# A change to a kernel

A Trainium2 kernel in raw Bass. Each change is traced through the code before it is run; then its result is given, and at the end why.

## The inputs

From the reference program:

~~~python
D_MODEL = 1024
BATCH = 1
SEQ = 256
DEPTH = 2
N_MIXERS = 2
N_RWKV_LAYERS = (DEPTH + 1) // 2
N_GMLP_LAYERS = DEPTH // 2
N_MEM = 256
RWKV_HEAD = 64
RWKV_HEADS = D_MODEL // RWKV_HEAD
LORA_DECAY = 64
LORA_AAA = 64
LORA_GATE = 160
GN_EPS = 64e-5
GMLP_CHUNK = 128
GMLP_WIDTH = 2 * D_MODEL
GMLP_GROUP_DIM = 128
GMLP_GROUPS = GMLP_WIDTH // GMLP_GROUP_DIM
XATTN_HEADS = 4
XATTN_HEAD_DIM = D_MODEL // XATTN_HEADS
D_FF = 2816
RMS_EPS = 1e-6
N_A_LAYERS = DEPTH // 2
N_B_LAYERS = DEPTH - N_A_LAYERS
A_HEADS = 8
A_KEY_DIM = 128
A_VAL_DIM = D_MODEL // A_HEADS
A_FORGET_DIM = A_HEADS * A_KEY_DIM
A_VAL_WIDTH = A_HEADS * A_VAL_DIM
A_IN_WIDTH = 2 * A_FORGET_DIM + 2 * A_VAL_WIDTH
A_CHUNK = 64
B_WINDOWS = (128, 512, 2048)
B_DILATIONS = (1, 4, 16)
B_GROUPS = 3
B_HEADS = 16
B_HEAD_DIM = D_MODEL // B_HEADS
B_QKV_WIDTH = B_GROUPS * B_HEADS * B_HEAD_DIM
B_BLOCK = 128
NUM_BUCKETS = 32
MAX_DISTANCE = 2048
EPS = 1e-6
_drawn_inputs = setup_inputs
def setup_inputs(seed=0):
    out = dict(first_inputs(seed))
    for name, value in second_inputs(seed + 1).items():
        if name != "x":
            out[name + "_2"] = value
    return out
def setup_inputs(seed=0):
    import zlib
    import numpy as np
    out = dict(_drawn_inputs(seed))
    spreads = {}
    factors = {'mem_norm': 4.624,
     'xattn_norm': 7.285,
     'rwkv_w1': 3.633,
     'rwkv_w2': 3.595,
     'rwkv_k_k': 2.846,
     'rwkv_ln_b': 6.795,
     'gmlp_v_norm': 5.664,
     'k_gain_2': 4.108,
     'b_q_gain_2': 3.857}
    for name, (base, spread) in spreads.items():
        noise = np.random.default_rng([zlib.crc32(name.encode()), seed]).standard_normal(out[name].shape)
        drawn = base * np.exp(spread * noise) if base else spread * noise
        out[name] = __import__('jax').numpy.asarray(drawn.astype(out[name].dtype))
    for name, factor in factors.items():
        out[name] = (out[name] * factor).astype(out[name].dtype)
    return out
~~~

## The kernel

This version passes the check below. Parts that the changes do not touch are left out, as marked.

~~~python
from contextlib import ExitStack
import math
import numpy as np
import concourse.bass as bass
from concourse import mybir
F32 = mybir.dt.float32
F32R = mybir.dt.float32r
I32 = mybir.dt.int32
ALU = mybir.AluOpType
ACT = mybir.ActivationFunctionType
AX = mybir.AxisListType
P = 128
T = 256
D = 1024
NC = D // P
F = 2816
FC = F // P
RING = 4
ENTRY_BANKS = (6, 7)
WIDE = FC // 2
EPS = 1e-6
KB = 1024
class Steps:
# ... lines 24 to 29 left out
    def wait(self, eng, label):
        eng.wait_ge(self.sem, self.counts.get(label, 1))
# ... lines 32 to 38 left out
    at, out = 0, {}
# ... lines 40 to 51 left out
COL, N_COLS = pack_columns(VECTORS)
LORA_W, LORA_A, LORA_G = 64, 64, 160
CHUNK = 64
HEAD = 64
GROUPS = 3
WINDOWS, DILATIONS = (128, 512, 2048), (1, 4, 16)
BUCKETS, MAX_DISTANCE = 32, 2048
REACH = 3 * P
NEG = -1e30
def square_masks():
# ... lines 62 to 65 left out
    for lv in range(6):
        b = 1 << lv
        m[f"pair{lv}"] = (r // (2 * b) == c // (2 * b)) & (r % (2 * b) < b) & (c % (2 * b) >= b)
# ... lines 69 to 79 left out
MASKS = ["identity", "ones", "head_ones", "strict", "incl", "causal"] + [f"pair{lv}" for lv in range(7)] + ["pair0_lower", "reset"]
# ... lines 81 to 94 left out
def plan(blocks):
    st = []
    for b in blocks:
        if b.startswith("ffn"):
            st.append(Stage(f"ffn_in{b[3]}", 2 * FC, 1, 8))
            st.append(Stage(f"ffn_out{b[3]}", NC, 2, WIDE))
        elif b == "mem":
            st.append(Stage("mem_kv", 2 * NC, 1, 8))
        elif b == "rwkv":
            st.extend(Stage(f"rwkv_{x}", NC, 1, 8) for x in "rkv")
            if "mem" in blocks:
                st.append(Stage("mem_kv", 2 * NC, 1, 8))
            st.append(Stage("rwkv_o", NC, 1, 8))
        elif b.startswith("xattn"):
            st.extend(Stage(f"{b}_{x}", NC, 1, 8) for x in "qo")
        elif b == "gmlp":
            st.append(Stage("gmlp_uv", 4 * NC, 1, 8))
            st.append(Stage("gmlp_o", NC, 2, 8))
        elif b == "hgrn":
            st.extend(Stage(f"hgrn_{x}", NC, 1, 8) for x in "qfigo")
        elif b == "dil":
            st.extend(Stage(f"dil_{x}{g}", NC, 1, 8) for x in "kqv" for g in range(GROUPS))
            st.append(Stage("dil_o", NC, 1, 8))
    seen, out = set(), []
    for s in st:
        if s.name not in seen:
            seen.add(s.name)
            out.append(s)
    base, row = 0, {8: 0, WIDE: 0}
# ... lines 124 to 127 left out
    for s, nxt in zip(out, out[1:] + [None]):
        s.ahead = nxt.width if nxt else 0
    return out, base, row
BLOCKS = ["ffn0", "rwkv", "mem", "xattn0", "ffn1", "ffn2", "gmlp", "xattn1", "ffn3", "final",
          "ffn4", "hgrn", "ffn5", "ffn6", "dil", "ffn7"]
GAIN_OF = {"ffn0": "ffn1_norm0", "rwkv": "mix_norm0", "xattn0": "xattn_norm0", "ffn1": "ffn2_norm0",
# ... lines 134 to 139 stand in the diff
        assert stage.iters == 2
        body(0, stage.width)
        between()
        body(1, stage.ahead)
        return
    full = stage.iters if stage.ahead == stage.width else stage.iters - 1
    if full > 1:
        with eng.Fori(start, full) as i:
# ... lines 148 to 154 left out
class Resources:
    def __init__(self, nc, ctx, io, counts):
        self.nc, self.io = nc, io
        def sb(name, shape, dt=F32):
            return ctx.enter_context(nc.sbuf_tensor(name, shape, dt))
        def sem(name):
            return ctx.enter_context(nc.semaphore(name))
        self.raw = sb("raw", [P, RING, WIDE * P])
        self.hi = sb("hi", [P, RING, WIDE * P], F32R)
        self.lo = sb("lo", [P, RING, WIDE * P], F32R)
        self.X = sb("X", [P, NC, T])
        self.R = sb("R", [P, T])
        self.STD = sb("STD", [P, T])
        self.SQSUM = sb("SQSUM", [P, T])
        self.SQ = sb("SQ", [P, 2, T])
        self.vec = sb("vec", [P, N_COLS])
        self.cols = sb("cols", [P, ONE_HOT + 15])
        self.masks = sb("masks", [P, len(MASKS), P])
# ... lines 173 to 180 stand in the diff
        self.memv = self.at("memv", 24 * KB, [P, 2, D])
        self.Kh = self.at("Kh", 16 * KB, [P, NC, T], F32R)
        self.Kl = self.at("Kl", 24 * KB, [P, NC, T], F32R)
        self.RKV = self.at("RKV", 84 * KB, [P, T])
        self.gate = self.at("gate", 32 * KB, [P, 2, T])
        self.sgate = self.at("sgate", 34 * KB, [P, 2, T])
# ... lines 187 to 194 stand in the diff
        self.hi_ready = sem("hi_ready")
        self.lo_ready = sem("lo_ready")
        self.slab_used = sem("slab_used")
        self.banks_freed = sem("banks_freed")
        self.h_hi, self.h_lo = sem("h_hi_ready"), sem("h_lo_ready")
# ... lines 200 to 215 left out
        self.out_stored = sem("out_stored")
        self.pe_done = Steps(sem("mixer_products"), counts.setdefault("mixer_products", {}))
        self.act_done = Steps(sem("mixer_activations"), counts.setdefault("mixer_activations", {}))
        self.dve_done = Steps(sem("mixer_vectors"), counts.setdefault("mixer_vectors", {}))
        self.pool_done = Steps(sem("mixer_pool"), counts.setdefault("mixer_pool", {}))
# ... lines 221 to 226 stand in the diff
        i = MASKS.index(name)
        return self.masks[:, i, :] if n == 1 else self.masks[:, i:i + n, :]
    def v1(self, name, c):
        return self.vec[:, COL[name] + c:COL[name] + c + 1]
    def col(self, i):
        return self.cols[:, i:i + 1]
class Shared:
# ... lines 234 to 240 left out
    def act_hi(self, act, s, q, width, turn):
# ... lines 242 to 247 left out
        act.activation(k.hi[:, q, :w], k.raw[:, q, :w], ACT.Copy).then_inc(k.hi_ready, 1)
    def dve_lo(self, dve, s, q, width):
# ... lines 250 to 254 left out
        dve.tensor_tensor(k.lo[:, q, :w], k.raw[:, q, :w], k.hi[:, q, :w].bitcast(F32),
                          ALU.subtract).then_inc(k.lo_ready, 1)
    def sp_stage(self, sp, st):
        k = self.k
        src, w = (k.io["w8"], 8 * P) if st.width == 8 else (k.io["w11"], WIDE * P)
        def body(i, shift):
            for q in range(RING):
# ... lines 262 to 264 left out
                sp.dma_start(k.raw[:, q, :w], src[bass.ds(st.row + shift + RING * i + q, 1), :, :].rearrange(
# ... lines 266 to 289 left out
        for kc in chunks:
# ... lines 291 to 304 left out
    def keys_hi(self, act, c):
        k = self.k
        act.activation(k.Kh[:, c, :], k.X[:, c, :], ACT.Copy, scale=k.v1("kv_norm", c)).then_inc(k.kv_hi, 1)
    def keys_lo(self, dve, c):
        k = self.k
        dve.wait_ge(k.kv_hi, c + 1)
        dve.scalar_tensor_tensor(k.Kl[:, c, :], k.X[:, c, :], k.v1("kv_norm", c), k.Kh[:, c, :].bitcast(F32),
                                 ALU.mult, ALU.subtract).then_inc(k.kv_lo, 1)
    def act_stage(self, act, st, follow=None, between=None, split_first=False):
# ... lines 314 to 322 left out
    def pe_stage(self, pe, st, moving, ready, between=None, after_first=None, rest=False, chunks_first=False, pair=False, entry=False):
# ... lines 324 to 342 left out
        def body(i, skip=0, parted=False):
            for q in range(skip, RING):
                s, kg = st.base + RING * i + q, q % st.per_tile
                pe.wait_ge(k.lo_ready, s + 1)
                if kg == 0:
                    pe.wait_ge(k.banks_freed, s + 1)
                out = k.bank[q - kg][:, :T]
                for kc in range(st.width):
                    if q < st.per_tile:
                        ready(kg, kc)
                    xh, xl = moving(kg, kc)
                    wh, wl = (w[:, q, kc * P:(kc + 1) * P] for w in (k.hi, k.lo))
                    first, last = kg == kc == 0, kg == st.per_tile - 1 and kc == st.width - 1
# ... lines 356 to 386 left out
        elif rest:
            with pe.Fori(1, st.iters) as i:
                body(i)
        elif entry:
# ... lines 391 to 394 left out
            self.norm(pe, "pe")
            self.pe_slab(pe, st.base + 3, k.bank[3], h, chunks=range(NC // 2, NC), first=False, spare=RING)
            for q, b in enumerate(ENTRY_BANKS):
# ... lines 398 to 401 left out
        elif after_first:
            first_pair(after_first)
            if pair:
                return
            body(0, 2, parted=True)
            with pe.Fori(1, st.iters) as i:
                body(i)
        else:
# ... lines 410 to 425 stand in the diff
        if scaled:
            dve.wait_ge(k.rstd_ready, self.norm_n["dve"])
        def body(i, ahead):
            for q in range(RING):
                s = st.base + RING * i + q
# ... lines 431 to 434 left out
                    ins = dve.tensor_tensor(dest(i, q), k.bank[q][:, :T], k.R[:], ALU.mult)
                else:
                    ins = dve.tensor_copy(dest(i, q), k.bank[q][:, :T])
                ins.then_inc(k.banks_freed, 1)
                self.dve_lo(dve, s + RING, q, ahead)
# ... lines 440 to 451 stand in the diff
                eng.activation(k.SQ[:, c % 2, :], src[:, c, :], ACT.Square).then_inc(k.sq_ready, 1)
# ... lines 453 to 460 stand in the diff
                    if self.norm_n["dve"]:
                        eng.wait_ge(k.ss_ready, self.norm_n["dve"])
                    ins = eng.tensor_copy(k.SQSUM[:], k.SQ[:, 0, :])
                else:
                    eng.wait_ge(k.sq_added, nq)
                    ins = eng.tensor_tensor(k.SQSUM[:], k.SQSUM[:], k.SQ[:, c % 2, :], ALU.add)
                ins.then_inc(k.sq_added, 1)
    def prep_all(self, eng, e, src, gain, split=True, square=True, wait=None):
        for c in range(NC):
            self.prep(eng, e, src, gain, c, split, square, wait)
# ... lines 471 to 474 left out
    def act_resid(self, act, st, gain, keys=False):
        k, split = self.k, gain not in UNSPLIT
        for c in range(NC):
            if c == NC - 1 and gain == "mix_norm0":
# ... lines 479 to 482 left out
            if gain:
                self.prep(act, "act", k.X, gain, c, split,
# ... lines 485 to 487 left out
            for kg in range(st.per_tile if st.per_tile > 1 else 0):
                w = st.width if s + kg + RING < st.base + st.slabs else st.ahead
                self.act_hi(act, s + kg + RING, (s + kg) % RING, w, (s + kg) // RING + 1)
        if gain:
            self.prepped("act", split)
            if gain != "mix_norm0":
                act.preload_act_table(ACT.Sqrt)
    def dve_resid(self, dve, st, coef, gain, keys=False):
        k, split = self.k, gain not in UNSPLIT
        late = st.per_tile == 1
        def prepare(c):
            dve.wait_ge(k.banks_freed, RING + st.base + (c + 1) * st.per_tile)
            self.prep(dve, "dve", k.X, gain, c, split)
        for c in range(NC):
# ... lines 502 to 505 left out
            if gain and late and c:
                prepare(c - 1)
            if gain and (c == NC - 1 or not late):
# ... lines 509 to 511 left out
            for kg in range(st.per_tile):
                w = st.width if s + kg + RING < st.base + st.slabs else st.ahead
                self.dve_lo(dve, s + kg + RING, (s + kg) % RING, w)
        if gain:
            self.prepped("dve", split)
    def norm(self, eng, e, then=None):
        k, n = self.k, self.norm_n[e]
        if e == "pe":
            self.square_n["pe"] += NC
            if not n:
                eng.wait_ge(k.norm_constants_loaded, 16 * 2)
            eng.wait_ge(k.sq_added, self.square_n["pe"])
            eng.matmul(k.bank[4][:, :T], k.ones, k.SQSUM[:], start=True, stop=True).then_inc(k.ss_ready, 1)
        elif e == "act":
            eng.wait_ge(k.ss_ready, n + 1)
            if n:
                eng.wait_ge(k.rstd_ready, n)
            eng.activation(k.STD[:], k.bank[4][:, :T], ACT.Sqrt, bias=k.col(C_EPS), scale=1.0 / D).then_inc(k.std_ready, 1)
            if then:
                eng.preload_act_table(then)
        else:
            eng.wait_ge(k.std_ready, n + 1)
            eng.reciprocal(k.R[:], k.STD[:]).then_inc(k.rstd_ready, 1)
        self.norm_n[e] += 1
    def norm_exp(self, eng, e):
        k, n = self.k, self.norm_n[e]
        if e == "act":
            eng.wait_ge(k.ss_ready, n + 1)
            eng.activation(k.STD[:], k.bank[4][:, :T], ACT.Ln, bias=k.col(C_EPS), scale=1.0 / D).then_inc(k.std_ready, 1)
            eng.wait_ge(k.std_ready, n + 1)
            eng.activation(k.R[:], k.STD[:], ACT.Exp, scale=-0.5).then_inc(k.rstd_ready, 1)
        self.norm_n[e] += 1
class FeedForward:
    def __init__(self, sh, name, order, nxt, keys_next=False, keys_now=False):
# ... lines 546 to 562 stand in the diff
        sh.norm(act, "act", ACT.Silu)
        if self.keys_now:
            sh.keys_hi(act, NC - 1)
        def body(i, ahead, split_before=False):
            for j in range(2):
                m, s = 2 * i + j, st.base + RING * i + 2 * j
                g = FC * self.n + m
                turn = st.base // RING + i + 1
                act.wait_ge(k.gate_scaled, g + 1)
                act.wait_ge(k.a_ready, g + 1)
                act.activation(k.sgate[:, j, :], k.gate[:, j, :], ACT.Silu).then_inc(k.silu_done, 1)
                if not (split_before and j == 0):
# ... lines 575 to 581 stand in the diff
            run(act, st, body, start=1)
        else:
            run(act, st, body)
        sh.act_resid(act, self.st_out, self.next_gain, self.keys_next)
    def dve(self, dve):
        sh, k, st = self.sh, self.k, self.st_in
        sh.norm(dve, "dve")
# ... lines 589 to 592 left out
        def body(i, ahead, split_before=False, entry_banks=False):
            for j in range(2):
                m, s = 2 * i + j, st.base + RING * i + 2 * j
                g = FC * self.n + m
# ... lines 597 to 605 left out
                dve.wait_ge(k.silu_done, g + 3)
                dve.wait_ge(k.banks_freed, RING + s + 2)
                dve.wait_ge(k.al_ready, g + 1)
                dve.tensor_tensor(k.act32[:, j, :], k.sgate[:, j, :], k.up[:, j, :], ALU.mult).then_inc(k.a_ready, 1)
                if not (split_before and j == 0):
# ... lines 611 to 618 stand in the diff
            body(1, st.width, entry_banks=True)
            run(dve, st, body, start=2)
        else:
            run(dve, st, body)
        sh.dve_resid(dve, self.st_out, 0.5, self.next_gain, self.keys_next)
class Memory:
    def __init__(self, sh):
        self.sh, self.k, self.st = sh, sh.k, sh.stage["mem_kv"]
        k = sh.k
        self.M = k.at("mem_x", 88 * KB, [P, NC, T])
        self.VT = k.at("mem_vt", k.A0 + 8 * KB, [P, NC, T])
    def pe_half(self, pe, i):
        sh, k, n = self.sh, self.k, self.sh.split_n["pe"]
        s, half = i // 2, i % 2
        sh.pe_slab(pe, self.st.base + s, k.bank[s], lambda kc: (k.Hh[:, kc, :], k.Hl[:, kc, :]),
                   (lambda kc: pe.wait_ge(k.h_lo, n + kc + 1)) if s == 0 else None, chunks=range(4 * half, 4 * half + 4),
                   first=half == 0, whole=half == 1, spare=RING)
    def pe_rest(self, pe):
        sh = self.sh
        sh.split_n["pe"] += NC
        sh.pe_stage_h(pe, self.st, rest=True)
# ... lines 640 to 647 left out
    def load(self, eng, half):
        sl = slice(NC // 2 * half, NC // 2 * (half + 1))
        eng.dma_start(self.M[:, sl, :], self.k.io["mem"][:, sl, :]).then_inc(self.k.mem_loaded[half], 16)
# ... lines 651 to 658 left out
        st = self.st
        self.sh.act_hi(act, st.base + s + RING, s % RING, st.width if s + RING < st.slabs else st.ahead, (st.base + s) // RING + 1)
    def dve_slab(self, dve, s):
        sh, k, st = self.sh, self.k, self.st
        at, q = st.base + s, s % RING
# ... lines 664 to 669 left out
    def act_values(self, act):
        k = self.k
        for b in range(4):
            k.pe_done.wait(act, f"mem.vt{b}")
            src = k.bank[4 + b][:].rearrange("p (c h j) -> p c h j", c=2, h=2)
            dst = k.memv[:, :, 2 * b * P:(2 * b + 2) * P].rearrange("p h (c j) -> p c h j", c=2)
            k.act_done.done(act.activation(dst, src, ACT.Copy), f"mem.v{b}")
class CrossAttention:
    HEADS, DH = 4, 256
    def __init__(self, sh, name, nxt):
        self.sh, self.k, self.name, self.next_gain = sh, sh.k, name, nxt
        self.sq, self.so = sh.stage[f"{name}_q"], sh.stage[f"{name}_o"]
        k = sh.k
        a, n = k.A0, name
# ... lines 684 to 688 left out
        self.st = k.at(n + "st", a + 32 * KB, [P, 4, 4, 2])
    def pe(self, pe):
        sh, k, n = self.sh, self.k, self.name
        sh.pe_first_stage(pe, self.sq)
# ... lines 693 to 731 left out
        sh.pe_stage(pe, self.so, lambda kg, kc: (self.Oh[:, kc, :], self.Ol[:, kc, :]),
                    lambda kg, kc: k.dve_done.wait(pe, f"{n}.ol{kc // 2}"))
    def act(self, act):
        sh, k, n = self.sh, self.k, self.name
        sh.norm(act, "act", ACT.Exp)
        sh.act_stage(act, self.sq)
        def exponentials(h):
# ... lines 739 to 741 left out
            for half in range(2):
                ins = act.activation(self.E[:, h % 2, half, :], k.bank[4 + h % 2][:, half * T:(half + 1) * T], ACT.Exp,
                                     bias=self.st[:, h, 1, half:half + 1], scale=1.0 / 16,
# ... lines 745 to 747 left out
        for h in range(self.HEADS):
# ... lines 749 to 753 left out
            k.act_done.done(act.activation(self.ET[:, h % 2, :], k.bank[6][:], ACT.Copy), f"{n}.et{h}")
            k.pe_done.wait(act, f"{n}.o{h}")
            out = self.Oh[:, 2 * h:2 * h + 2, :].rearrange("p c t -> p (c t)")
            k.act_done.done(act.activation(out, k.bank[7][:], ACT.Copy), f"{n}.oh{h}")
        sh.act_resid(act, self.so, self.next_gain)
    def dve(self, dve):
        sh, k, n = self.sh, self.k, self.name
        sh.norm(dve, "dve")
        sh.dve_project(dve, self.sq, lambda i, q: self.Q[:, bass.ds(RING * i + q, 1), :].rearrange("p a t -> p (a t)"))
        def maximum(h):
            k.pe_done.wait(dve, f"{n}.s{h}")
            src = k.bank[4 + h % 2][:].rearrange("p (b m) -> p b m", b=2)
            k.dve_done.done(dve.tensor_reduce(self.st[:, h, 0, :], src, AX.X, ALU.max), f"{n}.max{h}")
            k.dve_done.wait(dve, f"{n}.max{h}")
            k.dve_done.done(dve.tensor_scalar(self.st[:, h, 1, :], self.st[:, h, 0, :], -1.0 / 16, None, ALU.mult), f"{n}.nmax{h}")
        def low(h):
            k.act_done.wait(dve, f"{n}.oh{h}")
            k.dve_done.done(dve.tensor_tensor(self.Ol[:, 2 * h:2 * h + 2, :].rearrange("p c t -> p (c t)"), k.bank[7][:],
                                              self.Oh[:, 2 * h:2 * h + 2, :].rearrange("p c t -> p (c t)").bitcast(F32),
                                              ALU.subtract), f"{n}.ol{h}")
# ... lines 774 to 787 left out
class GatedMlp:
    G = 16
    def __init__(self, sh, name, nxt):
        self.sh, self.k, self.next_gain = sh, sh.k, nxt
        self.uv, self.so = sh.stage["gmlp_uv"], sh.stage["gmlp_o"]
        k, a = sh.k, sh.k.A0
# ... lines 794 to 807 left out
    def pe(self, pe):
        sh, k, G = self.sh, self.k, self.G
        sh.pe_first_stage(pe, self.uv, pair=True)
        def slab(s):
            sh.pe_slab(pe, self.uv.base + s, k.bank[s % RING], lambda kc: (k.Hh[:, kc, :], k.Hl[:, kc, :]), spare=RING)
# ... lines 813 to 847 left out
        sh.pe_stage(pe, self.so, lambda kg, kc: (self.Gh[:, 8 * kg + kc, :], self.Gl[:, 8 * kg + kc, :]),
                    lambda kg, kc: k.dve_done.wait(pe, f"g.gl{(8 * kg + kc) // 2}"))
    def act(self, act):
        sh, k, st, G = self.sh, self.k, self.uv, self.G
        act.dma_start(self.WS[:], k.io["ws"]).then_inc(k.mixer_loads, 16)
        act.dma_start(self.BS[:], k.io["bs"].partition_broadcast(P)).then_inc(k.mixer_loads, 16)
        sh.norm(act, "act", ACT.Gelu_apprx_tanh)
# ... lines 855 to 865 left out
        def deviation():
            act.preload_act_table(ACT.Sqrt)
            k.pe_done.wait(act, "g.ss")
            k.act_done.done(act.activation(k.STD[:], k.bank[4][:, :T], ACT.Sqrt, bias=k.col(C_EPS), scale=1.0 / (2 * D)), "g.std")
            act.preload_act_table(ACT.Gelu_apprx_tanh)
        def turned(b):
            k.pe_done.wait(act, f"g.vt{b}")
            out = self.VT[:, 4 * b:4 * b + 4, :].rearrange("p a d -> p (a d)")
            k.act_done.done(act.activation(out, k.bank[5 + b % 2][:], ACT.Copy), f"g.vt{b}")
        def product(b):
            k.dve_done.wait(act, f"g.usv{b}")
            k.act_done.done(act.activation(self.Gh[:, 2 * b:2 * b + 2, :], self.U[:, 2 * b:2 * b + 2, :], ACT.Copy), f"g.gh{b}")
# ... lines 878 to 881 left out
        for u in range(G):
# ... lines 883 to 888 left out
            for b in self.PRODUCTS.get(u - 1, ()):
                product(b)
        for u in range(G - 1, G + 1):
            for b in self.PRODUCTS.get(u, ()):
# ... lines 893 to 895 left out
    def dve(self, dve):
        sh, k, st, G = self.sh, self.k, self.uv, self.G
        sh.norm(dve, "dve")
# ... lines 899 to 912 left out
        def scale(g):
            v = self.V[:, g, :]
            k.dve_done.done(dve.scalar_tensor_tensor(v, v, k.v1("v_norm", g), self.RV[:], ALU.mult, ALU.mult), f"g.vn{g}")
# ... lines 916 to 928 left out
        def low(b):
            k.act_done.wait(dve, f"g.gh{b}")
            k.dve_done.done(dve.tensor_tensor(self.Gl[:, 2 * b:2 * b + 2, :], self.U[:, 2 * b:2 * b + 2, :],
                                              self.Gh[:, 2 * b:2 * b + 2, :].bitcast(F32), ALU.subtract), f"g.gl{b}")
# ... lines 933 to 940 left out
        for u in range(G):
# ... lines 942 to 946 left out
            if 0 <= u - 2 < 8:
                scale(2 * (u - 2))
                scale(2 * (u - 2) + 1)
            if 0 <= u - 6 < 8:
                mixed(u - 6)
            for b in self.PRODUCTS.get(u, ()):
                product(b)
            for b in self.PRODUCTS.get(u - 1, ()):
# ... lines 955 to 957 left out
class FinalNorm:
    def __init__(self, sh, name, nxt):
        self.sh, self.k, self.next_gain = sh, sh.k, nxt
    def pe(self, pe):
        self.sh.norm(pe, "pe")
        self.sh.pe_keep_awake(pe, 13, self.k.ones)
    def act(self, act):
        k = self.k
        self.sh.norm(act, "act")
        self.sh.prep_all(act, "act", k.X, self.next_gain, wait=lambda c: act.wait_ge(k.x_scaled, c + 1))
    def dve(self, dve):
        k = self.k
        self.sh.norm(dve, "dve")
        dve.wait_ge(k.rstd_ready, self.sh.norm_n["dve"])
        for c in range(NC):
            dve.scalar_tensor_tensor(k.X[:, c, :], k.X[:, c, :], k.v1("final_norm", c), k.R[:],
# ... lines 974 to 976 left out
class Hgrn2:
    H = 8
    def __init__(self, sh, name, nxt):
        self.sh, self.k, self.next_gain = sh, sh.k, nxt
        k, a = sh.k, sh.k.A0
        def big(n, offset, dt=F32):
            return k.at("h" + n, offset, [P, NC, T], dt)
        self.Q, self.CUM, self.K, self.V, self.G = (big(n, a + 8 * KB * j) for j, n in enumerate(("Q", "CUM", "K", "V", "G")))
# ... lines 985 to 987 left out
        self.S = k.at("hS", 24 * KB, [P, 2 * self.H, P])
        self.SX = k.at("hSX", 32 * KB, [P, self.H, P])
# ... lines 990 to 992 left out
        self.scaled = [n for n, s in enumerate(self.STEPS) if s != "diagonal"]
# ... lines 994 to 997 left out
    def subtract(self, eng, done, n):
        k, s, a, i = self.k, self.STEPS[n], self.level(n), self.scaled.index(n)
        if i >= 3:
            before = self.scaled[i - 3]
            k.pe_done.wait(eng, f"h.gram{before}.{self.quarters(before) - 1}")
# ... lines 1003 to 1010 left out
        done.done(eng.tensor_tensor(out, cum, ref, ALU.subtract), f"h.d{n}")
    def gram_bank(self, n, b):
        return self.k.bank[b + 4 * (n % 2 if n else 1)]
    def pe(self, pe):
        sh, k, H = self.sh, self.k, self.H
        sh.pe_first_stage(pe, sh.stage["hgrn_q"])
        for x in "fi":
            sh.pe_stage_h(pe, sh.stage[f"hgrn_{x}"])
# ... lines 1019 to 1055 left out
        for j in range(NC):
            sh.pe_slab(pe, g + j, k.bank[j % RING], lambda kc: (k.Hh[:, kc, :], k.Hl[:, kc, :]), spare=RING)
# ... lines 1058 to 1070 left out
        for b in range(4):
            bank = k.bank[4 + b]
            k.dve_done.wait(pe, f"h.take{last}.{b}")
            for j in range(2):
                h = 2 * b + j
                v0, v1 = self.VT[:, 0, h * P:(h + 1) * P], self.VT[:, 1, h * P:(h + 1) * P]
# ... lines 1077 to 1079 left out
                ins = pe.matmul(o1, v1, self.S[:, 2 * h + 1, :], start=False, stop=True)
# ... lines 1081 to 1084 left out
        sh.pe_stage(pe, sh.stage["hgrn_o"], lambda kg, kc: (self.Oh[:, kc, :], self.Ol[:, kc, :]),
                    lambda kg, kc: k.dve_done.wait(pe, f"h.ol{kc // 2}"), chunks_first=True)
    def act(self, act):
        sh, k, H = self.sh, self.k, self.H
        d = lambda ins, label: k.act_done.done(ins, label)
        sh.norm(act, "act", ACT.Exp)
        C = self.C
        k.dve_done.wait(act, "h.lbd")
        d(act.activation(C[:, 2:4, :], C[:, 0:2, :], ACT.Exp), "h.lbe")
        st = sh.stage["hgrn_q"]
        def silu(i, q):
            act.wait_ge(k.banks_freed, RING + st.base + RING * i + q + 1)
            a = self.Q[:, bass.ds(RING * i + q, 1), :].rearrange("p a t -> p (a t)")
            act.activation(a, a, ACT.Silu).then_inc(k.proj_act, 1)
        def decays(n):
            s, a = self.STEPS[n], self.level(n)
            k.dve_done.wait(act, f"h.d{n}")
            if s == "cross":
                right, left, src = a[:, :, P:], a[:, :, :P], self.CUM[:, :, P:]
            else:
                v = a[:].rearrange("p c (n b) -> p (c n) b", b=2 << s)
                right, left, src = v[:, :, 1 << s:], v[:, :, :1 << s], v[:, :, 1 << s:]
            d(act.activation(right, src, ACT.Exp), f"h.er{n}")
            if s != 0:
                d(act.activation(left, left, ACT.Exp, scale=-1.0), f"h.el{n}")
        def log_decay(h):
            s = self.LV[1][:, h, :]
            d(act.activation(s, s, ACT.Ln, bias=C[:, 6, h:h + 1], scale=C[:, 7, h:h + 1]), f"h.lnf{h}")
        def scale_key(h):
            s = self.K[:, h, :]
            d(act.activation(s, s, ACT.Copy, scale=C[:, 7, h:h + 1]), f"h.k{h}")
# ... lines 1116 to 1118 left out
        sh.act_stage(act, st, silu, split_first=True)
# ... lines 1120 to 1122 left out
        for j in range(NC):
            split("i", j)
            if j == 0:
                d(act.activation(self.K[:], self.CUM[:], ACT.Sigmoid, scale=-1.0), "h.nsig")
# ... lines 1127 to 1135 left out
        for j in range(NC):
            split("g", j)
            if j == 1:
                for b in range(4):
                    k.pe_done.wait(act, f"h.vt{b}")
                    dst = self.VT[:, :, 2 * b * P:(2 * b + 2) * P].rearrange("p h (c j) -> p c h j", c=2)
                    d(act.activation(dst, k.bank[4 + b][:].rearrange("p (c h j) -> p c h j", c=2, h=2), ACT.Copy), f"h.vt{b}")
# ... lines 1143 to 1149 left out
        for t in range(6):
# ... lines 1151 to 1154 left out
            if 1 <= t < 5:
# ... lines 1156 to 1158 left out
                d(act.activation(r, k.bank[4 + b][:].rearrange("p (h t) -> p h t", h=2), ACT.Ln, bias=k.col(C_EPS), scale=1.0 / P),
                  f"h.oln{b}")
                k.act_done.wait(act, f"h.oln{b}")
                d(act.activation(r, r, ACT.Exp, scale=-0.5), f"h.ors{b}")
            if t >= 2:
                b = t - 2
                k.dve_done.wait(act, f"h.o32{b}")
                d(act.activation(self.Oh[:, 2 * b:2 * b + 2, :], self.Y[:, 2 * b:2 * b + 2, :], ACT.Copy), f"h.oh{b}")
        sh.act_resid(act, sh.stage["hgrn_o"], self.next_gain)
    def dve(self, dve):
        sh, k, H, C = self.sh, self.k, self.H, self.C
# ... lines 1170 to 1172 left out
        sh.norm(dve, "dve")
        l0, l1 = (k.vec[:, COL[n]:COL[n] + NC] for n in ("lb0", "lb1"))
        d(dve.tensor_tensor(C[:, 4, :], l0, l1, ALU.max), "h.lbm")
        d(dve.tensor_tensor(C[:, 0, :], l0, C[:, 4, :], ALU.subtract), "h.lb0")
        d(dve.tensor_tensor(C[:, 1, :], l1, C[:, 4, :], ALU.subtract), "h.lbd")
# ... lines 1178 to 1183 left out
        def project(x, dst):
            sh.dve_project(dve, sh.stage[f"hgrn_{x}"],
                           lambda i, q: dst[:, bass.ds(RING * i + q, 1), :].rearrange("p a t -> p (a t)"))
# ... lines 1187 to 1200 left out
        def take(n, quarters=range(4)):
            s = self.STEPS[n]
            for b in quarters:
# ... lines 1204 to 1207 left out
                else:
                    out, m = self.S[:, 4 * b:4 * b + 4, :], bcast(k.mask("identity" if s == "diagonal" else f"pair{s}"), 4)
# ... lines 1210 to 1230 left out
        for j in range(NC):
# ... lines 1232 to 1237 left out
            if j == 6:
                k.dve_done.wait(dve, f"h.cum{H - 1}.1")
                self.subtract(dve, k.dve_done, 0)
        for j in range(NC):
            slab("g", self.G, j)
            if j == 0:
                dve.wait_ge(k.proj_act, NC)
                k.act_done.wait(dve, f"h.k{H - 1}")
                multiply(0)
            if j == 1:
                self.subtract(dve, k.dve_done, 1)
# ... lines 1249 to 1254 left out
            if j == 6:
                self.subtract(dve, k.dve_done, 2)
        last = len(self.STEPS) - 1
        for n in range(2, last - 1):
            multiply(n)
            self.subtract(dve, k.dve_done, self.scaled[self.scaled.index(n) + 1])
# ... lines 1261 to 1264 left out
        for t in range(7):
            if t < 4:
# ... lines 1267 to 1270 left out
                k.dve_done.done(dve.scalar_tensor_tensor(self.Y[:, sl, :], k.bank[4 + t][:].rearrange("p (h t) -> p h t", h=2),
                                                         k.v1("a_out_gain", 0), self.G[:, sl, :], ALU.mult, ALU.mult), f"h.yg{t}")
# ... lines 1273 to 1278 left out
            if t >= 3:
# ... lines 1280 to 1282 left out
                k.dve_done.done(dve.tensor_tensor(self.Ol[:, sl, :], self.Y[:, sl, :], self.Oh[:, sl, :].bitcast(F32), ALU.subtract),
                                f"h.ol{b}")
        sh.dve_resid(dve, sh.stage["hgrn_o"], 1.0, self.next_gain)
class Dilated:
    FIRST, ORDER = (tuple((x, g) for x in order for g in range(GROUPS)) for order in ("kqv", "qkv"))
    def __init__(self, sh, name, nxt):
        self.sh, self.k, self.next_gain = sh, sh.k, nxt
        k, a = sh.k, sh.k.A0
# ... lines 1291 to 1300 left out
        self.S = k.at("dS", a + 27 * KB, [P, 2, 9, P])
        self.st = k.at("dst", a + 37 * KB, [P, 4, 2, 2])
# ... lines 1303 to 1312 left out
        self.bias = nc.dram_tensor("dil_bias", (48, REACH), F32).ap()
        self.loads = 32 + k.loads_before
        k.loads_before += 32
    def order(self, c):
        return self.ORDER if c else self.FIRST
    def slab(self, c, x, g):
        return self.base + 9 * c + self.order(c).index((x, g))
# ... lines 1320 to 1334 left out
    def sp(self, sp):
        sh, k = self.sh, self.k
        for c in range(NC):
            for x, g in self.order(c):
# ... lines 1339 to 1341 left out
    def pe(self, pe):
        sh, k = self.sh, self.k
        n = sh.split_n["pe"]
        sh.split_n["pe"] += NC
        for c in range(NC):
            for i, (x, g) in enumerate(self.order(c)):
                s = self.slab(c, x, g)
                if x == "q":
                    sh.pe_slab(pe, s, self.bank(s), lambda kc: (k.Hh[:, kc, :], k.Hl[:, kc, :]),
                               (lambda kc: pe.wait_ge(k.h_lo, n + kc + 1)) if c == g == 0 else None)
# ... lines 1352 to 1357 left out
                if c == 0 and i == 1:
                    sh.norm(pe, "pe")
# ... lines 1360 to 1381 left out
        sh.pe_slab(pe, s, k.bank[0], moving, ready, chunks=early, whole=False)
# ... lines 1383 to 1387 left out
        sh.pe_slab(pe, s, k.bank[0], moving, ready, chunks=late, first=False, whole=False)
# ... lines 1389 to 1409 left out
    def pe_values(self, pe, c):
# ... lines 1411 to 1415 left out
        first, rest = (k.bank[b] for b in self.value_banks(c))
        for half in range(2):
            for g in range(GROUPS):
                j = GROUPS * half + g
                out = first[:, j * P:(j + 1) * P] if j < 4 else rest[:, (j - 4) * P:(j - 3) * P]
# ... lines 1421 to 1450 left out
    def pe_transposes(self, pe, c, half):
# ... lines 1452 to 1456 left out
        for n, (b, j) in enumerate(places):
# ... lines 1458 to 1473 left out
    def act(self, act):
        sh, k = self.sh, self.k
# ... lines 1476 to 1478 left out
        for c in range(NC):
            for i, (x, g) in enumerate(self.order(c)):
                s = self.slab(c, x, g)
                sh.act_hi(act, s + RING, s % RING, 8, s // RING + 1)
                if c == 0 and i == 1:
                    k.pe_done.wait(act, "d.bias")
                    d(act.activation(self.BR[:], k.bank[7][:48, :REACH], ACT.Copy), "d.bias")
                    k.act_done.wait(act, "d.bias")
                    act.dma_start(self.bias, self.BR[:]).then_inc(k.mixer_stores, 16)
                    sh.norm(act, "act")
                    act.preload_act_table_set("natural_log_exp_and_others")
                    act.wait_ge(k.rstd_ready, sh.norm_n["act"])
                    d(act.activation(self.RR[:], k.R[:, ::-1], ACT.Copy), "d.rr")
# ... lines 1492 to 1525 left out
    def act_load(self, act, c):
# ... lines 1527 to 1529 left out
        for e in range(2):
            src = bass.AP(self.bias.tensor, (2 * c + e) * REACH, [[1, P], [16 * REACH, GROUPS], [1, T]])
            act.dma_start(self.B[c % 2][:, e], src).then_inc(k.pair_loaded[c % 2], 16)
# ... lines 1533 to 1538 left out
    def act_key_scales(self, act, c):
# ... lines 1540 to 1542 left out
        k.act_done.done(act.activation(self.RK[:, :2, :].rearrange("p g t -> p (g t)"), k.bank[5][:], ACT.Ln, bias=eps,
                                       scale=1.0 / HEAD), f"d.lk{c}")
        k.act_done.done(act.activation(self.RK[:, 2, :], k.bank[6][:, :T], ACT.Ln, bias=eps, scale=1.0 / HEAD), f"d.lk{c}")
        k.act_done.wait(act, f"d.lk{c}")
        k.act_done.done(act.activation(self.RK[:], self.RK[:], ACT.Exp, scale=-0.5), f"d.rk{c}")
    def act_query_scales(self, act, c):
# ... lines 1549 to 1551 left out
        k.act_done.done(act.activation(r, k.bank[7][:, :12], ACT.Ln, bias=k.col(C_EPS), scale=1.0 / HEAD), f"d.lq{c}")
        k.act_done.wait(act, f"d.lq{c}")
        k.act_done.done(act.activation(r, r, ACT.Exp, scale=-0.5), f"d.rq{c}")
    def act_values(self, act, c):
        k = self.k
        k.pe_done.wait(act, f"d.vt{c}")
        first, rest = (k.bank[b] for b in self.value_banks(c))
        flat = self.VT[:].rearrange("p h g f -> p (h g f)")
        k.act_done.done(act.activation(flat[:, :512], first[:], ACT.Copy), f"d.vt{c}")
        k.act_done.done(act.activation(flat[:, 512:], rest[:, :T], ACT.Copy), f"d.vt{c}")
# ... lines 1562 to 1568 left out
    def act_probabilities(self, act, c, half):
        k, at = self.k, self.block(half, 0, 0)
        k.pe_done.wait(act, f"d.t{c}.{half}")
        for b, n in self.turned_banks(c, half):
            k.act_done.done(act.activation(self.PT[:, at:at + n, :], k.bank[b][:, :n * P].rearrange("p (a t) -> p a t", a=n),
                                           ACT.Copy), f"d.pt{c}.{half}")
# ... lines 1575 to 1579 left out
    def act_heads(self, act, c):
        k = self.k
        k.pe_done.wait(act, f"d.o{c}.0")
        k.act_done.done(act.activation(self.out(self.Oh, c), self.turned(), ACT.Copy), f"d.oh{c}")
    def dve(self, dve):
        sh, k = self.sh, self.k
        d = lambda ins, label: k.dve_done.done(ins, label)
        kg, qg = (k.vec[:, COL[n]:COL[n] + GROUPS] for n in ("k_gain", "q_gain"))
# ... lines 1588 to 1667 left out
class Rwkv7:
# ... lines 1669 to 1674 left out
        self.sh, self.k, self.next_gain = sh, sh.k, nxt
        k = sh.k
        self.st = {x: sh.stage[f"rwkv_{x}"] for x in "rkvo"}
        def big(n, kb, dt=F32):
            return k.at("r" + n, kb * KB, [P, NC, T], dt)
        self.H, self.DX = big("H", 0), big("DX", 8)
# ... lines 1681 to 1684 left out
        self.R, self.K, self.V, self.SIG, self.A, self.G = (big(n, kb) for n, kb in
            (("R", 72), ("K", 80), ("V", 48), ("SIG", 88), ("A", 96), ("G", 56)))
# ... lines 1687 to 1725 left out
    def sp(self, sp):
        k = self.k
        for dst, src in ((self.W1[:], k.io["lora_w1"]), (self.A1[:], k.io["lora_a1"]), (self.LOWER[:], k.io["lower"]),
                         (self.G1[:, :, :P], k.io["lora_g1"][:, :, :P])):
            sp.dma_start(dst, src).then_inc(k.mixer_loads, 16)
# ... lines 1731 to 1733 left out
    def pe(self, pe):
        sh, k, st = self.sh, self.k, self.st
# ... lines 1736 to 1738 left out
        def project(x, between=None):
            hi, lo = self.split[x]
            sh.pe_stage(pe, st[x], lambda kg, kc: (hi[:, kc, :], lo[:, kc, :]),
                        lambda kg, kc: k.dve_done.wait(pe, f"r.rlo{kc}" if x == "r" else f"r.{x}lo"), between,
# ... lines 1743 to 1758 left out
        for pair in range(4):
# ... lines 1760 to 1772 left out
        for j in range(2):
            for pair in range(4):
                if not j:
                    k.act_done.wait(pe, f"r.l2{4 + pair}")
# ... lines 1777 to 1796 left out
        sh.pe_stage(pe, st["o"], lambda kg, kc: (self.Oh[:, kc, :], self.Ol[:, kc, :]),
                    lambda kg, kc: k.dve_done.wait(pe, f"r.ol{kc}"))
# ... lines 1799 to 1822 left out
        k, sh, base = self.k, self.sh, self.st["v"].base
# ... lines 1824 to 1847 left out
        k, sh, c = self.k, self.sh, NC - 1
# ... lines 1849 to 2004 left out
    def pe_after(self, pe, c):
        k, z, AR = self.k, c % 2, self.ar(c)
        AX, VT, BKT, LN, MQ = self.AX[z], self.VT[z], self.BKT[z], self.LN[z], self.MQ[z]
# ... lines 2008 to 2099 left out
    def act(self, act):
        sh, k, st = self.sh, self.k, self.st
        d = lambda ins, label: k.act_done.done(ins, label)
        load = lambda dst, src: act.dma_start(dst, src).then_inc(k.mixer_loads, 16)
# ... lines 2104 to 2107 left out
        for pair in range(4):
# ... lines 2109 to 2126 left out
        for n in range(12):
            kind, pair = ("wa"[n % 2], n // 2) if n < 8 else ("g", n - 8)
# ... lines 2129 to 2189 left out
    def act_round(self, act, n):
# ... lines 2191 to 2193 left out
        after, before, pre, post = 0 <= a < NC, 0 <= b < NC, p < NC, 0 <= o < NC
# ... lines 2195 to 2257 left out
        if before:
            k.pe_done.wait(act, f"r.t2{b}")
            src = k.bank[6][:].rearrange("p (k h f) -> p h k f", k=2, h=2)
# ... lines 2261 to 2266 left out
        sh, k, st = self.sh, self.k, self.st
# ... lines 2268 to 2498 left out
        sh, k, st = self.sh, self.k, self.st
# ... lines 2500 to 2564 left out
def make_blocks(sh, blocks):
    out, n_ffn = [], 0
    flow = [b for b in blocks if b != "mem"]
    for n, b in enumerate(flow):
        nxt = flow[n + 1] if n + 1 < len(flow) else None
        gain = "final_norm" if nxt == "final" else GAIN_OF.get(nxt)
# ... lines 2571 to 2580 left out
        sh = Shared(k, blocks)
# ... lines 2582 to 2584 left out
        sh.memory = memory
# ... lines 2586 to 2670 left out
def lay_out(a, blocks):
# ... lines 2672 to 2707 left out
    ffn = [(a["ffn1_w_in"][0], a["ffn1_w_out"][0]), (a["ffn2_w_in"][0], a["ffn2_w_out"][0]),
# ... lines 2709 to 2712 left out
    for st in plan(blocks)[0]:
# ... lines 2714 to 2737 left out
def kernel(**inputs):
# ... lines 2739 to 2742 left out
    for _ in range(2):
        nc = bacc.Bacc("TRN2", target_bir_lowering=False, num_devices=1)
        io = {n: nc.dram_tensor(f"in_{n}", x.shape, F32, kind="ExternalInput").ap() for n, x in arrays.items()}
        io["out"] = nc.dram_tensor("out_x", (P, NC, T), F32, kind="ExternalOutput").ap()
# ... lines 2747 to 2749 left out
~~~

## The check

Each version is built for the chip and then run in the instruction-level simulator with its race detector on. The run must end, and the outputs must be finite and agree with the reference within bounds. A version can fail by a data race, a semaphore race, a deadlock, NaN or inf, wrong values, a read of memory that it has not written, or a refusal by the build. The simulator fills memory that was never written with NaN and refuses most reads of bytes that still belong to an earlier tile.

## Change 1, to the kernel above

~~~diff
--- before.py
+++ after.py
@@ -134,6 +134,8 @@
            "ffn2": "ffn1_norm1", "gmlp": "mix_norm1", "xattn1": "xattn_norm1", "ffn3": "ffn2_norm1",
            "ffn4": "norm_gain00", "hgrn": "norm_gain01", "ffn5": "norm_gain02",
            "ffn6": "norm_gain10", "dil": "norm_gain11", "ffn7": "norm_gain12"}
+PHASE_H = ((64, 128), (32, 32), (0, 64), (96, 160), (64, 160), (0, 32), (32, 96), (96, 128))
+PHASE_A = ((64, 96), (0, 96), (32, 128), (64, 64), (96, 192), (32, 64), (96, 96), (0, 0))
 UNSPLIT = ("final_norm", "mix_norm0")
 def run(eng, stage, body, between=None, start=0):
     if between:
@@ -173,8 +175,8 @@
         self.sel = sb("sel", [P, NC * 16])
         self.base = -(-nc.sbuf_base // 64) * 64
         self.room = nc.sbuf_usable_end - self.base
-        self.arena = sb("arena", [P, (self.room - 128) // 4])
-        self.limit = self.room - 128
+        self.arena = sb("arena", [P, (self.room - 64) // 4])
+        self.limit = self.room
         self.Hh = self.at("Hh", 0, [P, NC, T], F32R)
         self.Hl = self.at("Hl", 8 * KB, [P, NC, T], F32R)
         self.memk = self.at("memk", 16 * KB, [P, NC, T])
@@ -187,8 +189,13 @@
         self.up = self.at("up", 36 * KB, [P, 2, T])
         self.act32 = self.at("act32", 38 * KB, [P, 2, T])
         self.A0 = 40 * KB
-        self.Ah = self.at("Ah", self.A0, [P, FC, T], F32R)
-        self.Al = self.at("Al", self.A0 + 22 * KB, [P, FC, T], F32R)
+        self.H = {None: (self.Hh, self.Hl)}
+        self.A = []
+        for n, (h, a) in enumerate(zip(PHASE_H, PHASE_A)):
+            self.H[GAIN_OF[f"ffn{n}"]] = tuple(self.at(f"H{x}{n}", 8 * KB * j + h[j], [P, NC, T], F32R)
+                                               for j, x in enumerate("hl"))
+            self.A.append(tuple(self.at(f"A{x}{n}", self.A0 + 22 * KB * j + a[j], [P, FC, T], F32R)
+                                for j, x in enumerate("hl")))
         self.bank = [ctx.enter_context(nc.psum_tensor(f"bank{b}", [P, 512], F32)) for b in range(8)]
         self.ident, self.ones, self.head_ones = self.mask("identity"), self.mask("ones"), self.mask("head_ones")
         self.landed = [sem(f"slab_landed{q}") for q in range(RING)]
@@ -221,6 +228,7 @@
         self.loads_before = 0
     def at(self, name, offset, shape, dt=F32):
         size = 4 * int(np.prod(shape[1:]))
+        offset += P * ((offset >= 16 * KB) + (offset >= 84 * KB))
         assert offset + size <= self.limit, (name, offset, size, self.limit)
         return self.nc.alloc_sbuf_tensor_at(name, shape, dt, offset=self.base + offset)
     def mask(self, name, n=1):
@@ -410,16 +418,17 @@
             body(0, parted=True)
             with pe.Fori(1, st.iters) as i:
                 body(i)
-    def pe_first_stage(self, pe, st, pair=False):
+    def pe_first_stage(self, pe, st, pair=False, gain=None):
         self.split_n["pe"] += NC
-        self.pe_stage_h(pe, st, lambda: self.norm(pe, "pe"), pair=pair)
-    def pe_entry_stage(self, pe, st):
+        self.pe_stage_h(pe, st, lambda: self.norm(pe, "pe"), pair=pair, gain=gain)
+    def pe_entry_stage(self, pe, st, gain):
         k = self.k
         self.split_n["pe"] += NC
-        self.pe_stage_h(pe, st, entry=True)
-    def pe_stage_h(self, pe, st, after_first=None, rest=False, pair=False, entry=False):
+        self.pe_stage_h(pe, st, entry=True, gain=gain)
+    def pe_stage_h(self, pe, st, after_first=None, rest=False, pair=False, entry=False, gain=None):
         k, n = self.k, self.split_n["pe"] - NC
-        self.pe_stage(pe, st, lambda kg, kc: (k.Hh[:, kc, :], k.Hl[:, kc, :]),
+        Hh, Hl = k.H[gain]
+        self.pe_stage(pe, st, lambda kg, kc: (Hh[:, kc, :], Hl[:, kc, :]),
                       lambda kg, kc: pe.wait_ge(k.h_lo, n + kc + 1), after_first=after_first, rest=rest, pair=pair, entry=entry)
     def dve_project(self, dve, st, dest, scaled=True, before=None, between=None):
         k = self.k
@@ -440,12 +449,13 @@
         run(dve, st, body, between)
     def prep(self, eng, e, src, gain, c, split=True, square=True, wait=None):
         k = self.k
+        Hh, Hl = k.H.get(gain, k.H[None])
         ns, nq = self.split_n[e] + c, self.square_n[e] + c
         if e == "act":
             if wait:
                 wait(c)
             if split:
-                eng.activation(k.Hh[:, c, :], src[:, c, :], ACT.Copy, scale=k.v1(gain, c)).then_inc(k.h_hi, 1)
+                eng.activation(Hh[:, c, :], src[:, c, :], ACT.Copy, scale=k.v1(gain, c)).then_inc(k.h_hi, 1)
             if square:
                 if nq >= 2:
                     eng.wait_ge(k.sq_added, nq - 1)
@@ -453,8 +463,8 @@
         else:
             if split:
                 eng.wait_ge(k.h_hi, ns + 1)
-                eng.scalar_tensor_tensor(k.Hl[:, c, :], src[:, c, :], k.v1(gain, c),
-                                         k.Hh[:, c, :].bitcast(F32), ALU.mult, ALU.subtract).then_inc(k.h_lo, 1)
+                eng.scalar_tensor_tensor(Hl[:, c, :], src[:, c, :], k.v1(gain, c),
+                                         Hh[:, c, :].bitcast(F32), ALU.mult, ALU.subtract).then_inc(k.h_lo, 1)
             if square:
                 eng.wait_ge(k.sq_ready, nq + 1)
                 if c == 0:
@@ -546,17 +556,19 @@
         self.sh, self.k, self.n, self.next_gain = sh, sh.k, order, nxt
         self.keys_next, self.keys_now = keys_next, keys_now
         self.st_in, self.st_out = sh.stage[f"ffn_in{name[3]}"], sh.stage[f"ffn_out{name[3]}"]
+        self.gain = GAIN_OF[name]
+        self.Ah, self.Al = self.k.A[order]
     def pe(self, pe):
         sh, k = self.sh, self.k
         if self.n == 0:
             pe.wait_ge(k.x_loaded[0], 16)
             sh.pe_keep_awake(pe, 5, k.X[:, 0, :P], k.X[:, 1, :])
-            sh.pe_entry_stage(pe, self.st_in)
+            sh.pe_entry_stage(pe, self.st_in, self.gain)
         else:
-            sh.pe_first_stage(pe, self.st_in)
+            sh.pe_first_stage(pe, self.st_in, gain=self.gain)
         done = 2 + FC * self.n
         sh.pe_stage(pe, self.st_out,
-                    lambda kg, kc: (k.Ah[:, kg * WIDE + kc, :], k.Al[:, kg * WIDE + kc, :]),
+                    lambda kg, kc: (self.Ah[:, kg * WIDE + kc, :], self.Al[:, kg * WIDE + kc, :]),
                     lambda kg, kc: pe.wait_ge(k.al_ready, done + WIDE * kg + kc + 1))
     def act(self, act):
         sh, k, st = self.sh, self.k, self.st_in
@@ -575,7 +587,7 @@
                     sh.act_hi(act, s + RING, 2 * j, ahead, turn)
                     sh.act_hi(act, s + 1 + RING, 2 * j + 1, ahead, turn)
                 act.wait_ge(k.a_ready, g + 3)
-                act.activation(k.Ah[:, bass.ds(m, 1), :].rearrange("p a t -> p (a t)"), k.act32[:, j, :],
+                act.activation(self.Ah[:, bass.ds(m, 1), :].rearrange("p a t -> p (a t)"), k.act32[:, j, :],
                                ACT.Copy).then_inc(k.ah_ready, 1)
         if self.n == 0:
             body(0, st.width, split_before=True)
@@ -611,8 +623,8 @@
                     sh.dve_lo(dve, s + 1 + RING, 2 * j + 1, ahead)
                 dve.wait_ge(k.ah_ready, g + 1)
                 dve.wait_ge(k.a_ready, g + 3)
-                dve.tensor_tensor(k.Al[:, bass.ds(m, 1), :].rearrange("p a t -> p (a t)"), k.act32[:, j, :],
-                                  k.Ah[:, bass.ds(m, 1), :].rearrange("p a t -> p (a t)").bitcast(F32),
+                dve.tensor_tensor(self.Al[:, bass.ds(m, 1), :].rearrange("p a t -> p (a t)"), k.act32[:, j, :],
+                                  self.Ah[:, bass.ds(m, 1), :].rearrange("p a t -> p (a t)").bitcast(F32),
                                   ALU.subtract).then_inc(k.al_ready, 1)
         if self.n == 0:
             body(0, st.width, split_before=True)
~~~

### Trace

1. The hunks, in order.
- `PHASE_H` and `PHASE_A`: eight pairs of byte phases.
- Arena: `(self.room - 64) // 4` words, and `limit = self.room` (both used `room - 128`).
- `k.H`: a pair H0..H7 for each ffn gain, and `H[None]` for the old pair. `k.A`: eight Ah/Al pairs replace `Ah`/`Al`.
- `at()`: adds 128 bytes for offsets from 16 KiB, and 128 more from 84 KiB.
- `pe_first_stage`, `pe_entry_stage`, `pe_stage_h`: take a gain and choose the moving pair by it.
- `prep`: writes the pair found by gain.
- `FeedForward`: sets `self.gain` and `self.Ah`/`self.Al`; its PE, ACT and DVE uses follow.
- No semaphore, PSUM bank or count changes, and no shape but the arena's.

2. Do hi and lo of one H pair overlap? Hi n is [h0, 8192+h0) and lo n starts at 8192+h1. The pairs (64,128), (32,32), (0,64), (96,160), (64,160), (0,32), (32,96), (96,128) all have h0 <= h1. Hi and lo are disjoint, touching exactly for n=1.

3. Does lo H run into the region at 16 KiB? Lo starts below 16 KiB, so it gets no shift and ends at 16384+h1. `memk` and `Kh` start at 16384+128 = 16512. For n = 0 and 7 the end is 16512, exactly touching; for n = 1, 2, 5, 6 it is lower. For n = 3 and 4 it is 16544, which covers 32 bytes of `memk`/`Kh`. This needs a lifetime check.

4. Lifetime for n=3. `GAIN_OF["ffn3"]` is `ffn2_norm1`, prepared in the residual of xattn1. The last chunk of lo, c=7, holds the overlap. xattn1 is the last cross attention in `BLOCKS`, so `memk` has no later user there. Its score products come before the output stage in PE program order. DVE reaches `prepare(7)`, or the equivalent prep, only with output-stage banks finished. The Trainium skill states that matmuls start and complete in program order, so a product seen from the output stage means the `memk` reads ended. The overwrite hits dead bytes.

5. Lifetime for n=4. FinalNorm prepares with `self.next_gain`, that is `GAIN_OF["ffn4"]`, giving H4. `memk` and `Kh` are dead. Printed hgrn tensors start at 24 KiB, 32 KiB or from A0. Whether a hidden hgrn tensor sits at 16 KiB is left out. Mixer vector work follows ffn4's residual in DVE order, and that follows ffn4's input stage on PE. Only a hidden early DMA load could matter.

6. The A pairs. Hi starts at 40960+128+a0 and is 22528 bytes long, ending at 63616+a0; lo starts at 63488+128+a1 = 63616+a1. Every a0 <= a1: (64,96), (0,96), (32,128), (64,64), (96,192), (32,64), (96,96), (0,0). Lo ends at 86144+a1. The region from 84 KiB starts at 86016+256 = 86272. For a1 <= 128 the end is at most 86272. For n=4, a1=192, the end is 86336, so 64 bytes pass into what sits at 84 KiB. The printed tenant there is `RKV`, which is not written until ffn6, after ffn4. `act32` ends at 40960+128, at or below every hi start. `mem_x` at 88 KiB is far above ffn0's end of 86240.

7. Do shifted buffers break ordering between neighbours in time? H2 chunk c and H1 chunk c differ by -32 bytes (hi), so a write can touch an adjacent chunk of the old buffer. In ffn1 the old H is read only in the input stage. Prep of the next H occurs in the out-stage residual, behind `banks_freed` of out-stage products. All input-stage reads are over, every chunk of them, so an adjacent chunk is equally safe. For A: Ah6 ends at 63712 while Al5 starts at 63680, a 32-byte overlap. ffn5's out stage reads Al5; Ah6 is written after `a_ready` g+3, which depends on ffn6 gate products later in PE order. Safe. ACT writing Ah for m=21 touches the first bytes of its own Al only if a0 > a1, which never holds.

8. Does every reader take the pair its writer filled? Residual prep before ffn n uses `gain = GAIN_OF.get(nxt)`; the PE uses `self.gain = GAIN_OF[name]`. The eight keys `ffn1_norm0`, `ffn2_norm0`, `ffn1_norm1`, `ffn2_norm1`, `norm_gain00`, `02`, `10`, `12` are distinct. Mixers (`xattn_norm0`, `mix_norm1`, `xattn_norm1`, `norm_gain01`, `norm_gain11`) fall to `k.H[None]`, which is `k.Hh`/`k.Hl`. Their PE calls pass no gain, or name `k.Hh` directly, as in `GatedMlp.slab` and `Dilated.pe`. `mix_norm0` and `final_norm` are unsplit. `self.n` is order, matching the name digit if `make_blocks` counts ffn blocks in sequence.

9. Entry path of ffn0. `self.pe_slab(pe, st.base + 3, k.bank[3], h, ...)` uses `h`, and `first_pair` serves later ffns; their definitions are left out. If either named `k.Hh` rather than `moving`, the PE would read the wrong bytes. `pe_stage` has `moving` as a parameter and serves other operands too, and the printed `body` uses `moving(kg, kc)`. The printed lines give no sign of a fault; the definition remains unseen.

10. Does `at()` break an existing layout? The shift is monotone in start offset, so tensors disjoint before remain disjoint: rK at 80 KiB ends at 88 KiB+128 and SIG starts at 88 KiB+256. Same-offset aliases (`memk`/`Kh`, `memv`/`Kl`) move together. Only a staggered overlay across 16 KiB or 84 KiB with chunk-by-chunk reuse could be disturbed, by a 128-byte spill. No printed pair does that; hidden tensors cannot be judged.

11. Space. The top tensors rise by 256 while the limit rises by 128, so the tallest needs 128 bytes of old slack. The total cannot be formed because `N_COLS` and the hidden offsets are missing. The assertion still bounds everything by `sbuf_usable_end`. The 64 bytes past the arena stay inside usable SBUF, and no allocation of SBUF follows in the printed constructor.

12. Operand legality: all phases are multiples of 32 bytes, so fp32 and F32R starts stay element aligned, as the Trainium skill's SBUF alignment rule requires. Partitions still start at 0, so quadrants are unchanged. `bass.ds(m, 1)` on `self.Ah` keeps the same [P, FC, T] shape.

13. Weighing. No certain fault appears. The riskiest new accesses are the 32-byte spill of H lo 3 onto `memk` and the 64-byte spill of Al 4 past 84 KiB. The first closes through out-stage `banks_freed` behind PE order, the second through `RKV` not being written until ffn6. Residual risk lies in the hidden `h`, hidden overlays and the space assertion. The forecast is a pass.

Verdict before the run: it passes the check (chance of passing: 82 in 100).

### Result

The version passed the check. It also gave the right result on a Trainium2 chip.

## Why change 1 passed

A near version failed with a data race:

~~~text
RaceCondition: Single-core race (core 0)
WRITE(Hh2_68) without proper synchronization with prior op READ(Hl2_69) which is PE instruction #6433, but this WRITE is only synchronized with PE instructions through #6410.
Prior Instruction I-15886 :  PE Matmult out=[dt.float32@bank1_set:[[512, 128], [1, 256]]] in=[dt.float32r@Hl2_69_set:[[2048, 128], [1, 256]], dt.float32r@hi_set+1408:[[5632, 128], [1, 128]]] start_tensor_calc=False stop_tensor_calc=False tile_size=(128, 128) tile_position=(0, 0) 
[cut]
~~~

From that version to this one:

~~~diff
--- before.py
+++ after.py
@@ -135,6 +135,6 @@
            "ffn4": "norm_gain00", "hgrn": "norm_gain01", "ffn5": "norm_gain02",
            "ffn6": "norm_gain10", "dil": "norm_gain11", "ffn7": "norm_gain12"}
-PHASE_H = ((32, 32), (96, 96), (64, 0), (0, 64), (32, 96), (0, 32), (96, 32), (64, 32))
-PHASE_A = ((64, 96), (0, 96), (32, 0), (64, 64), (32, 64), (96, 0), (96, 64), (0, 0))
+PHASE_H = ((64, 128), (32, 32), (0, 64), (96, 160), (64, 160), (0, 32), (32, 96), (96, 128))
+PHASE_A = ((64, 96), (0, 96), (32, 128), (64, 64), (96, 192), (32, 64), (96, 96), (0, 0))
 UNSPLIT = ("final_norm", "mix_norm0")
 def run(eng, stage, body, between=None, start=0):
~~~

The easiest place to break is the seam between the two halves of one pair. `self.at(f"H{x}{n}", 8 * KB * j + h[j], ...)` puts hi at h[0], ending at 8192 + h[0], and lo at 8192 + h[1]. They are disjoint only when h[0] <= h[1]. All eight pairs of the new `PHASE_H` satisfy this, with (32, 32) exactly touching.

The near version had (64, 0) at index 2. There `Hh2` ends at 8256 and `Hl2` starts at 8192, so the last 64 bytes of hi chunk 7 are the first 64 of lo chunk 0. The message names WRITE(`Hh2_68`) against READ(`Hl2_69`) at offset 0, the chunk 0 operand, into bank1 with weights at `hi_set+1408`, ring slot 1. For the H chunks PE waits only for `k.h_lo, n + kc + 1`, so chunk 0 may be read before ACT writes chunk 7. The write is likely c = 7, since only that chunk overlaps.

Indices 6 (96, 32) and 7 (64, 32) had the same fault, as had (32, 0), (96, 0) and (96, 64) in the old `PHASE_A`; none of these is named by a run. The new A pairs also keep a[0] <= a[1]. The deciding rule comes from the code, and the message confirms it.

The trace in hindsight. The forecast was right. Step 2 decided it for H and step 6 for A, by testing h0 <= h1 and a0 <= a1; the near version broke exactly that order. Step 2 did not say why an overlap would race: PE starts on lo chunk 0 while later hi chunks are still unwritten. The pass settles the doubts about the space assertion (step 11), the hidden `h` and first-pair path (step 9) and hidden overlays (steps 5 and 10) as far as the check reaches; the chip result agrees. Those four steps rested on left-out lines, and the claim in step 6 about `RKV` rested partly on them.

To carry over. When adjacent buffers get individual byte phases, compute each end against the neighbour's start for every index. Where a consumer waits chunk by chunk, any overlap between the halves of one live pair can be read before the other half is fully written.
